# A change to a kernel

A Trainium2 kernel in Tile. Each change is traced through the code before it is run; then its result is given, and at the end why.

## The inputs

From the reference program:

~~~python
D_MODEL = 1024
BATCH = 1
SEQ = 512
DEPTH = 2
N_MIXERS = 3
BLOCK = 128
ROPE_THETA = 500000.0
ROPE_FRAC = 4
EPS = 1e-6
NEG_INF = -1e30
A_HEADS = 8
A_QK_DIM = 128
A_ROPE_DIM = A_QK_DIM // ROPE_FRAC
A_NOPE_DIM = A_QK_DIM - A_ROPE_DIM
A_V_DIM = 128
A_KV_RANK = 256
IDX_HEADS = 16
IDX_DIM = 64
TOPK_MAX = 256
B_HEADS = 16
B_KV_HEADS = 4
B_HEAD_DIM = 64
B_WINDOW = 128
C_HEADS = 8
C_HEAD_DIM = 128
C_BRANCHES = ((128, 1), (512, 4), (2048, 16))
MEM_LEN = 256
MEM_HEADS = 4
MEM_HEAD_DIM = 64
MEM_WIDTH = MEM_HEADS * MEM_HEAD_DIM
D_FF = 2816
CONV_WIDTH = 3
MIX_WIDTH = 1024
OUT_IN = MIX_WIDTH + MEM_WIDTH
A_SPLITS = (A_HEADS * A_QK_DIM, A_KV_RANK, A_ROPE_DIM, IDX_HEADS * IDX_DIM, IDX_DIM, IDX_HEADS, MEM_WIDTH)
B_SPLITS = (B_HEADS * B_HEAD_DIM, B_KV_HEADS * B_HEAD_DIM, B_KV_HEADS * B_HEAD_DIM, MEM_WIDTH)
C_SPLITS = (C_HEADS * C_HEAD_DIM, C_HEADS * C_HEAD_DIM, C_HEADS * C_HEAD_DIM, MEM_WIDTH)
N_A = len(range(0, DEPTH, N_MIXERS))
EXPAND = 2
def setup_inputs(seed=0):
    out = dict(first_inputs(seed))
    for name, value in second_inputs(seed + 1).items():
        if name != "x":
            out[name + "_2"] = value
    return out
def setup_inputs(seed=0):
    import zlib
    import numpy as np
    out = dict(_drawn_inputs(seed))
    spreads = {}
    factors = {'g_mem': 8.0,
     'a_kv_norm': 6.797,
     'b_sinks': 5.94,
     'f_conv_b': 2.875,
     'a_norm_2': 5.295,
     'kv_norm_2': 64.0,
     'cmp_pos_k_2': 58.858,
     'cmp_pos_v_2': 30.176,
     'b_norm_2': 64.0,
     'final_norm_2': 29.799,
     'g_ffn': 3.87}
    for name, (base, spread) in spreads.items():
        noise = np.random.default_rng([zlib.crc32(name.encode()), seed]).standard_normal(out[name].shape)
        drawn = base * np.exp(spread * noise) if base else spread * noise
        out[name] = __import__('jax').numpy.asarray(drawn.astype(out[name].dtype))
    for name, factor in factors.items():
        out[name] = (out[name] * factor).astype(out[name].dtype)
    return out
~~~

## The kernel

This version passes the check below. Parts that the changes do not touch are left out, as marked.

~~~python
from contextlib import ExitStack, contextmanager
import numpy as np
import concourse.bass as bass
import concourse.tile as tile
from concourse import mybir
from concourse._compat import with_exitstack
F32 = mybir.dt.float32
FR = mybir.dt.float32r
I32 = mybir.dt.int32
AF = mybir.ActivationFunctionType
ALU = mybir.AluOpType
AX = mybir.AxisListType
PSUM = bass.MemoryType.PSUM
S = 512
# ... lines 15 to 29 left out
):
    _COLS[_name] = (_n, _w)
    _n += _w
NPAR = _n
ROW_OFF = [0, 128, 384, 768]
PT_OFF = [0, 512, 1024, 896]
WAIT = object()
LOADED = object()
class Queue:
    def __init__(self, kern):
        self.kern = kern
        self.tasks, self.sides = [], []
    def aside(self, gen, name=None):
        self.sides.append([gen, name, 0])
    def add(self, gen, name=None):
        self.tasks.append([gen, name, 0])
    def advance(self, task):
        r = next(task[0])
        if r is LOADED:
            task[2] = 1
            return self.advance(task)
        task[2] += 1
        return r
    def ahead(self):
        if len(self.tasks) > 1 and self.tasks[0][2] > 3 and not self.tasks[1][2] and self.kern.wlive < self.kern.wmax:
            self.tasks[1][2] = 1
            r = next(self.tasks[1][0])
            assert r is LOADED or r is WAIT
    def step(self):
        for task in list(self.sides):
            try:
                self.advance(task)
            except StopIteration:
                self.sides.remove(task)
        for n, task in enumerate(self.tasks[:2]):
            try:
                if self.advance(task) is not WAIT:
                    self.ahead()
                    return True
            except StopIteration:
                self.tasks.pop(n)
                return True
        return False
    def fill(self, n):
        while n > 0 and self.tasks and self.step():
            n -= 1
    def until(self, name):
        n = 0
        while any(t[1] == name for t in self.tasks + self.sides):
            n = 0 if self.step() else n + 1
            assert n < 100
    def drain(self):
        n = 0
        while self.tasks or self.sides:
            n = 0 if self.step() else n + 1
            assert n < 100
def run(gen):
    for _ in gen:
        pass
def pipeline(heads, skew, queue, fill):
    n = len(heads)
    for i in range(-skew, n):
# ... lines 92 to 97 left out
        queue.fill(fill)
# ... lines 99 to 103 left out
class Kern:
    def __init__(self, ctx, tc, d, out, npg=51):
# ... lines 106 to 110 left out
        self.whp = pool("wh", 3)
        self.wlp = pool("wl", 3)
        self.smp = pool("sm", 24)
        self.ps_mm = pool("ps_mm", 2, space=PSUM)
        self.ps_s = pool("ps_s", 2, space=PSUM)
        self.ps_t = pool("ps_t", 2, space=PSUM)
        self.ps_o = pool("ps_o", 2, space=PSUM)
        self.wn = self.bn = 0
        self.wlive, self.wmax = 0, 3
# ... lines 120 to 132 left out
    def ysplit(self, src):
        hl = []
        for _ in range(2):
            hl.append(self.yp.tile([128, S], FR, tag="y", name="y") if self.yfree else self.page(FR))
# ... lines 137 to 139 left out
    def page(self, dt=F32):
        return self.pgp.tile([128, S], dt, tag="pg", name="pg")
    def sm(self, n, dt=F32):
        t = self.smp.tile([128, 16], dt, tag="sm", name="sm")
        return t[:, 0:n]
    def mmt(self):
        return self.ps_mm.tile([128, S], F32, tag="mm", name="mm")
    def anyb(self):
        self.bn += 1
        return (self.mmt, self.tt, self.ot)[self.bn % 3]()
    def st(self):
        return self.ps_s.tile([128, S], F32, tag="s", name="s")
    def tt(self):
        return self.ps_t.tile([128, S], F32, tag="t", name="t")
    def ot(self):
        return self.ps_o.tile([128, S], F32, tag="o", name="o")
# ... lines 156 to 158 left out
    def split(self, src, hi, lo, he="A", le="V"):
        nc = self.nc
        if he == "A":
            nc.scalar.copy(out=hi, in_=src)
# ... lines 163 to 166 left out
    def mul(self, out, a, b, e="V"):
        (self.nc.vector if e == "V" else self.nc.gpsimd).tensor_tensor(out=out, in0=a, in1=b, op=ALU.mult)
    def add(self, out, a, b, e="V"):
        (self.nc.vector if e == "V" else self.nc.gpsimd).tensor_tensor(out=out, in0=a, in1=b, op=ALU.add)
    def mm(self, out, lhsT, rhs, start, stop):
        self.nc.tensor.matmul(out=out, lhsT=lhsT, rhs=rhs, start=start, stop=stop)
    def mm3(self, out, lh, ll, rh, rl, start, stop):
        self.mm(out, lh, rh, start, False)
        self.mm(out, lh, rl, False, False)
        self.mm(out, ll, rh, False, stop)
    def wload(self, dram, c0, cn):
        nc = self.nc
        raw = self.wrp.tile([128, 1024], F32, tag="wr", name="wr")
        nc.sync.dma_start(out=raw[:, 0:cn], in_=dram[:, c0:c0 + cn])
        hi = self.whp.tile([128, 1024], FR, tag="wh", name="wh")
        lo = self.wlp.tile([128, 1024], FR, tag="wl", name="wl")
        self.wn += 1
        dve = self.lo_dve and self.wn % self.lo_dve == 0
        self.split(raw[:, 0:cn], hi[:, 0:cn], lo[:, 0:cn], "A", "V" if dve else "P")
        return hi, lo
    def proj(self, *args, **kw):
        run(self.proj_g(*args, **kw))
    def proj_g(self, ps, dram, rhs, M=128, chunk=8, K=None, first=0):
        K = (K or len(rhs)) - first
        n = -(-K // chunk)
        per = -(-K // n)
        ws = []
        def load():
            c0 = per * len(ws)
            ws.append(self.wload(dram, (first + c0) * M, (min(K, c0 + per) - c0) * M))
            self.wlive += 1
        for k in range(K):
            if k // per == len(ws):
                load()
                if k == 0:
                    yield LOADED
            while first + k >= len(rhs):
                yield WAIT
            wh, wl = ws[k // per]
            rh, rl = rhs[first + k]
            sl = slice((k % per) * M, (k % per + 1) * M)
            self.mm3(ps, wh[:, sl], wl[:, sl], rh, rl, k == 0, k == K - 1)
            if k % per == 2 and len(ws) < n and self.wlive < self.wmax:
                load()
            if k % per == per - 1 or k == K - 1:
                self.wlive -= 1
            yield
    def setup(self):
# ... lines 215 to 217 left out
        self.ident = const.tile([128, 128], F32, name="ident")
        nc.gpsimd.memset(self.ident, 1.0)
        nc.gpsimd.affine_select(out=self.ident, in_=self.ident, pattern=[[1, 128]], compare_op=ALU.is_equal,
                                fill=0.0, base=0, channel_multiplier=-1)
# ... lines 222 to 227 left out
        nc.gpsimd.affine_select(out=self.cmask[:, 384:512], in_=self.cmask[:, 384:512], pattern=[[-1, 128]],
                                compare_op=ALU.is_ge, fill=NEG, base=0, channel_multiplier=1)
        self.bmask = const.tile([128, 256], F32, name="bmask")
        nc.gpsimd.memset(self.bmask, 0.0)
        nc.gpsimd.affine_select(out=self.bmask, in_=self.bmask, pattern=[[-1, 256]],
                                compare_op=ALU.is_ge, fill=NEG, base=128, channel_multiplier=1)
        nc.gpsimd.affine_select(out=self.bmask, in_=self.bmask, pattern=[[1, 256]],
                                compare_op=ALU.is_ge, fill=NEG, base=-1, channel_multiplier=-1)
        self.kmask = const.tile([128, 4, 32], F32, name="kmask")
        nc.gpsimd.memset(self.kmask, 0.0)
        nc.gpsimd.affine_select(out=self.kmask, in_=self.kmask, pattern=[[128, 4], [-16, 32]],
                                compare_op=ALU.is_ge, fill=NEG, base=-31, channel_multiplier=1)
    def rope_angles(self, pos, both):
# ... lines 241 to 250 left out
        nc.vector.tensor_scalar(out=ang, in0=posf, scalar1=self.col("inv"), scalar2=None, op0=ALU.mult)
        yield
        for shift in (0.25, 0.0):
            k = self.page()
            nc.vector.tensor_scalar(out=k, in0=ang, scalar1=float(np.float32(1 / twopi)), scalar2=shift,
                                    op0=ALU.mult, op1=ALU.add)
# ... lines 257 to 260 left out
            for n, c in enumerate((c1, c2, c3)):
                nc.vector.scalar_tensor_tensor(out=r, in0=k, scalar=-c, in1=r if n else ang, op0=ALU.mult, op1=ALU.add)
# ... lines 263 to 266 left out
            both.append(r)
            yield
    def rope_sin(self, both):
        for r in both:
            self.nc.scalar.activation(out=r, in_=r, func=AF.Sin)
        self.nc.vector.tensor_scalar(out=both[1], in0=both[1], scalar1=self.col("sgn"), scalar2=None, op0=ALU.mult)
        return both
    def scaled_rows(self, cs, rb, r0, r1, e):
# ... lines 275 to 278 left out
        nc.scalar.copy(out=r[0][n0:n1], in_=rb[n0:n1])
        for o, t in zip(r, cs):
            self.mul(o[r0:r1], t[r0:r1], rb[r0:r1], e)
        return r
    def sq_add(self, acc, src, g=None, last=False):
        nc = self.nc
        sq = self.page()
        kw = {} if g is None else {"scale": g}
# ... lines 287 to 291 left out
    def ms_col(self, acc, nblk, scale, eps=EPS):
        nc = self.nc
        ps = self.st()
# ... lines 295 to 298 left out
        ms = self.sm(nblk)
        nc.vector.tensor_scalar(out=ms, in0=ps[:, 0:2 * nblk].rearrange("p (i two) -> p i two", two=2)[:, :, 0],
                                scalar1=scale, scalar2=eps, op0=ALU.mult, op1=ALU.add)
        return ms
    def rsqrt(self, ms):
        n = ms.shape[-1]
        rc = self.sm(n)
        self.nc.gpsimd.tensor_tensor(out=rc, in0=ms, in1=self.mhalf[:, 0:n], op=ALU.pow)
        return rc
    def bcast(self, rc):
        nc = self.nc
        n = rc.shape[-1]
        dg = self.page()
        dv = dg[:, 0:128 * n].rearrange("p (i t) -> p i t", i=n)
        self.mul(dv, self.ident[:, None, :].to_broadcast([128, n, 128]), rc.unsqueeze(2).to_broadcast([128, n, 128]))
        ps = self.st()
        self.mm(ps[:, 0:128 * n], self.ones, dg[:, 0:128 * n], True, True)
        rb = self.page()
        nc.scalar.copy(out=rb[:, 0:128 * n], in_=ps[:, 0:128 * n])
        return rb
    def stats(self, acc, nblk=4, scale=1.0 / D):
        rc = self.rsqrt(self.ms_col(acc, nblk, scale))
        return rc, self.bcast(rc)
    def stats_g(self, acc, n1, n2, nblk, scale, done):
        for _ in range(n1):
            yield WAIT
        rc = self.rsqrt(self.ms_col(acc, nblk, scale))
        for _ in range(n2):
            yield WAIT
        done(rc, self.bcast(rc))
    def norm_g(self, acc, r):
        yield from self.stats_g(acc, 0, 1, 4, 1.0 / D, lambda *a: r.extend(a))
    def opening(self, gens, stats, at=(10, 16)):
# ... lines 332 to 340 left out
    def gsplit(self, x, gname, k):
# ... lines 342 to 344 left out
        nc.scalar.activation(out=hi, in_=x, func=AF.Copy, scale=g)
        nc.vector.scalar_tensor_tensor(out=lo, in0=x, scalar=g, in1=hi.bitcast(F32), op0=ALU.mult, op1=ALU.subtract)
        return hi, lo
    def scaled(self, cs, rb, e="V"):
        r = []
        for t in cs:
            p = self.page()
            self.mul(p, t, rb, e)
            r.append(p)
        return r
    def rope(self, ps, cs, masks=(SWAP8,)):
        nc = self.nc
        C, Sn = cs
# ... lines 358 to 366 left out
    def stack2(self, q, le="V"):
# ... lines 368 to 370 left out
        nc.scalar.copy(out=s0[0:64], in_=q[0:64])
        nc.scalar.copy(out=s1[64:128], in_=q[64:128])
# ... lines 373 to 375 left out
    def rep_split(self, k, r0, hi, lo, le="V"):
# ... lines 377 to 379 left out
        nc.scalar.copy(out=hi[r0:r0 + 64], in_=src)
        nc.scalar.copy(out=hi[o:o + 64], in_=src)
# ... lines 382 to 384 left out
    def score64(self, ps, qs, blk, kh, kl):
        t = slice(128 * blk, 128 * blk + 128)
        self.mm(ps, qs[:, t], kh, True, False)
        self.mm(ps, qs[:, t], kl, False, True)
    def normalise(self, row, r4, segs, e):
        nc = self.nc
        for i, (o, n) in enumerate(segs):
# ... lines 392 to 394 left out
            else:
                nc.vector.tensor_scalar(out=row[:, o:o + n], in0=row[:, o:o + n], scalar1=r, scalar2=None, op0=ALU.mult)
    def transpose_rows(self, row, banks):
# ... lines 398 to 400 left out
        at = 0
        for blocks in banks:
            ps = self.tt()
            for b, o in enumerate(blocks):
                nc.tensor.transpose(out=ps[:, 128 * b:128 * b + 128], in_=row[:, o:o + 128], identity=self.ident)
# ... lines 406 to 412 left out
    def causal_head(self, score, masks, scale, values, gate=None):
        nc = self.nc
        st = {}
        def scores():
            row = st["row"] = self.rowp.tile([128, 1280], F32, tag="row", name="row")
            m4, l4 = self.sm(4), self.sm(4)
            for i in range(4):
# ... lines 420 to 422 left out
                nc.vector.tensor_tensor_reduce(
                    out=row[:, ROW_OFF[i]:ROW_OFF[i] + n], in0=ps[:, 0:n], in1=masks[i], scale=1.0, scalar=-3e38,
                    op0=ALU.add, op1=ALU.max, accum_out=m4[:, i:i + 1])
            nm = self.sm(4)
            nc.vector.tensor_scalar(out=nm, in0=m4, scalar1=-scale, scalar2=None, op0=ALU.mult)
            for i in range(4):
                seg = row[:, ROW_OFF[i]:ROW_OFF[i] + 128 * (i + 1)]
                nc.scalar.activation(out=seg, in_=seg, func=AF.Exp, scale=scale, bias=nm[:, i:i + 1],
                                     accum_out=l4[:, i:i + 1])
            st["l4"] = l4
        def finish():
            row, l4, r4 = st["row"], st["l4"], self.sm(4)
            nc.vector.tensor_scalar(out=r4, in0=l4, scalar1=1e-30, scalar2=None, op0=ALU.max)
            nc.vector.reciprocal(out=r4, in_=r4)
            if gate is not None:
                self.mul(r4, r4, gate)
            self.normalise(row, r4, [(ROW_OFF[i], 128 * (i + 1)) for i in range(4)], "P")
        def transpose():
            st["t"] = self.transpose_rows(st["row"], self.CAUSAL_BANKS)
# ... lines 442 to 447 left out
    def causal_blocks(self, vs, th, tl):
# ... lines 449 to 452 left out
        self.nc.scalar.copy(out=tmp[0:64], in_=o[64:128])
# ... lines 454 to 471 left out
        hl = []
# ... lines 473 to 485 left out
    def mem_kv(self, layer, done, each):
# ... lines 487 to 498 left out
        vs = [self.page(FR) for _ in range(2)]
        chunks = [self.wload(self.d["w_mem_v"][layer], 1024 * c, 1024) for c in range(2)]
        self.wlive += 2
        yield LOADED
        for b in range(2):
            ps = self.anyb()
            t = slice(128 * b, 128 * b + 128)
            for kk in range(8):
                wh, wl = chunks[kk // 4]
                xh, xl = self.mem_hl[kk]
                w = slice(256 * (kk % 4), 256 * (kk % 4) + 256)
                self.mm3(ps[:, 0:256], xh[:, t], xl[:, t], wh[:, w], wl[:, w], kk == 0, kk == 7)
                if kk == 7:
                    self.wlive -= 1
                yield
            v = vs[b].rearrange("p (h two d) -> p h two d", h=4, two=2)
            src = ps[:, 0:256].rearrange("p (h d) -> p h d", h=4)
            rc = self.mem_rc[:, b:b + 1]
            nc.scalar.activation(out=v[:, :, 0, :], in_=src, func=AF.Copy, scale=rc)
            nc.vector.scalar_tensor_tensor(out=v[:, :, 1, :], in0=src, scalar=rc, in1=v[:, :, 0, :].bitcast(F32),
                                           op0=ALU.mult, op1=ALU.subtract)
            each()
        done(kh, kl, vs)
    def mem_heads(self, qm, kv, out):
        nc = self.nc
        scale = 64 ** -0.5
        kh, kl, vs = kv
        ops = {}
        def head(h):
            t, a = divmod(h, 2)
            sl = slice(256 * a, 256 * a + 256)
            st = {}
            def scores():
                row = st["row"] = self.rowp.tile([128, 1280], F32, tag="row", name="row")
                m4, nm = self.sm(4), self.sm(4)
                l4 = st["l4"] = self.sm(4)
                for b in range(2):
# ... lines 536 to 540 left out
                    nc.vector.tensor_scalar(out=nm[:, 2 * b:2 * b + 2], in0=m4[:, 2 * b:2 * b + 2], scalar1=-scale,
                                            scalar2=None, op0=ALU.mult)
                    for c in range(2):
                        i = 2 * b + c
                        nc.scalar.activation(out=row[:, 256 * i:256 * i + 256], in_=ps[:, 256 * c:256 * c + 256],
                                             func=AF.Exp, scale=scale, bias=nm[:, i:i + 1], accum_out=l4[:, i:i + 1])
            def finish():
                r4 = self.sm(4)
                nc.vector.reciprocal(out=r4, in_=st["l4"])
                self.normalise(st["row"], r4, [(256 * i, 256) for i in range(4)], "P")
            def transpose():
                st["t"] = self.transpose_rows(st["row"], [[256 * i + 128 * j for i in range(4)] for j in range(2)])
            def values():
                th, tl = st["t"]
                o = self.ot()
                self.pv64(o, [(vs[j].rearrange("p (h d) -> p h d", h=4)[:, h, :], th[:, 512 * j:512 * j + 512],
# ... lines 557 to 560 left out
                if a == 1:
                    out.append(self.fsplit(ops[t]))
            return Head(scores, finish, transpose, values)
        return [head(h) for h in range(4)]
    def out_proj(self, queue, dram, rhs, K, x, gname=None, g2=None, cut=0):
        r = {"x": [], "hl": [], "acc": None, "acc2": None}
        part = {}
        def early(m):
            xm = x(m)
            ps = self.mmt()
            yield from self.proj_g(ps, dram[m], rhs, K=cut)
            part[m] = self.page()
            self.add(part[m], ps, xm)
        def task(m):
            xm = part[m] if cut else x(m)
            ps = self.mmt()
            yield from self.proj_g(ps, dram[m], rhs, K=K, first=cut)
            xn = self.page()
            self.add(xn, ps, xm)
            r["x"].append(xn)
            if gname is not None:
                r["hl"].append(self.gsplit(xn, gname, m))
# ... lines 583 to 591 left out
    def mixer_a(self, x, g, pos, put, out_g):
        nc, d = self.nc, self.d
        scale = 128 ** -0.5
        w = d["a_w_in"]
        hl, accs = [], [None, None]
        def first_task(t, bank):
            ps = pst[t] = bank()
            yield from self.proj_g(ps, w[t], hl, K=8)
        banks = [self.mmt, self.tt, self.ot, self.tt, self.ot, self.mmt, self.tt, self.ot, self.mmt]
        queue = Queue(self)
# ... lines 602 to 606 left out
        for m in range(8):
            xm = xs[m]
            hl.append(self.gsplit(xm, g, m))
# ... lines 610 to 631 left out
        rc, rb = norm
# ... lines 633 to 644 left out
        wt = self.tt()
        for i in range(4):
            nc.tensor.transpose(out=wt[:, 128 * i:128 * i + 128], in_=kt[:, 128 * i:128 * i + 128], identity=self.ident)
        widx = self.const.tile([128, 4, 16], F32, name="widx")
        nc.vector.tensor_scalar(out=widx, in0=wt.rearrange("p (i c) -> p i c", i=4)[:, :, 80:96],
                                scalar1=float(np.float32(1024 ** -0.5)), scalar2=None, op0=ALU.mult)
        accs = [None] + [self.page() for _ in range(3)]
        def indexer(h):
            t, a = divmod(h, 2)
            for i in range(1, 4):
# ... lines 655 to 660 left out
                if h == 0:
                    nc.vector.tensor_scalar(out=accs[i][:, 0:n], in0=r[:, 0:n], scalar1=wc, scalar2=None, op0=ALU.mult)
                else:
                    nc.vector.scalar_tensor_tensor(out=accs[i][:, 0:n], in0=r[:, 0:n], scalar=wc, in1=accs[i][:, 0:n],
                                                   op0=ALU.mult, op1=ALU.add)
# ... lines 666 to 672 left out
        def rounds(n):
            for _ in range(min(n, left[0])):
                for i in range(1, 4):
                    m8 = self.sm(8)
# ... lines 677 to 680 left out
                if not left[0]:
                    for i in range(1, 4):
                        a = accs[i][:, 0:128 * (i + 1)]
                        nc.vector.tensor_scalar(out=a, in0=a, scalar1=TAKEN, scalar2=NEG, op0=ALU.not_equal, op1=ALU.mult)
        craw, cacc, kvm, chl = [], [], [], []
        def c_task(t):
            ps = self.anyb()
            for n, p in enumerate(self.proj_g(ps, w[17 + t], hl)):
# ... lines 689 to 693 left out
            craw.append(c)
            cacc.append(self.sq_add(None, c))
            if t == 1:
                queue.aside(self.stats_g(cacc, 4, 16, 4, 1.0 / 256, c_norm), "c")
                queue.aside(self.mem_norm(), "mn")
        def c_norm(rc, crb):
            for t in range(2):
                cn = self.page()
                nc.vector.scalar_tensor_tensor(out=cn, in0=craw[t], scalar=self.col("a_kv_norm", t), in1=crb, op0=ALU.mult, op1=ALU.mult)
                chl.append(self.fsplit(cn))
        qm, qa, kk, vh = [], {}, {}, {}
        def qm_task(t):
            ps = self.anyb()
            yield from self.proj_g(ps, w[19 + t], hl)
# ... lines 708 to 710 left out
            qm.append(self.stack2(q))
        def q_task(t):
            ps = self.anyb()
            yield from self.proj_g(ps, w[9 + t], hl)
            rounds(1)
            qa[t] = self.fsplit(self.rope(ps, cs32, (SWAP16,)), "P")
        def v_task(hg):
            wh, wl = self.wload(d["a_w_uv"], 1024 * hg, 1024)
            self.wlive += 1
            yield LOADED
            for b in range(4):
                ps = self.anyb()
                t = slice(128 * b, 128 * b + 128)
                for k in range(2):
                    c = slice(512 * k, 512 * k + 512)
                    self.mm3(ps, chl[k][0][:, t], chl[k][1][:, t], wh[:, c], wl[:, c], k == 0, k == 1)
                    yield
                vh[hg, b] = self.fsplit(ps)
            self.wlive -= 1
        def k_task(hg):
            ukh, ukl = self.wload(d["a_w_uk"], 768 * hg, 768)
            self.wlive += 1
            yield LOADED
            for hh in range(4):
                h = 4 * hg + hh
                ps = self.mmt()
                for k in range(2):
                    c = slice((2 * hh + k) * 96, (2 * hh + k) * 96 + 96)
                    self.mm3(ps[0:96], ukh[:, c], ukl[:, c], chl[k][0], chl[k][1], k == 0, k == 1)
# ... lines 740 to 745 left out
            self.wlive -= 1
# ... lines 747 to 756 left out
        queue.until(3)
# ... lines 758 to 760 left out
        for t in range(8):
            indexer(2 * t)
            rotate(t + 2)
            if t < 4:
                queue.until(t + 4)
            else:
                queue.fill(8)
            indexer(2 * t + 1)
            stack(t + 2)
        for i in range(1, 4):
            sl = accs[i][:, 128 * i:128 * i + 128]
            nc.gpsimd.affine_select(out=sl, in_=sl, pattern=[[-1, 128]], compare_op=ALU.is_ge, fill=FILL, base=0,
# ... lines 773 to 776 left out
        def head(h):
            hg, hh = divmod(h, 4)
            def score(sp, i, n):
                while h not in kk:
                    assert queue.step()
                t = slice(128 * i, 128 * i + 128)
# ... lines 783 to 787 left out
            def values(th, tl):
                o = self.ot()
                c = slice(128 * hh, 128 * hh + 128)
                for j in range(4):
                    q = slice(PT_OFF[j], PT_OFF[j] + 512 - 128 * j)
                    v = vh[hg, j]
                    self.mm3(o[:, 128 * j:512], v[0][:, c], v[1][:, c], th[:, q], tl[:, q], j == 0, j == 3)
                rhs.append(self.fsplit(o))
            return self.causal_head(score, masks, scale, values)
        queue.until("v")
# ... lines 798 to 801 left out
        queue.fill(4)
        pipeline(self.mem_heads(qm, kvm, rhs) + [head(h) for h in range(8)], 3, queue, 5.3)
        queue.drain()
        return res
    def mixer_b(self, x, hl, stats, cs16, kv1, out_g):
        nc, d = self.nc, self.d
        scale = 64 ** -0.5
# ... lines 809 to 812 left out
        self.opening([self.proj_g(pss[t], w[8 + t], hl) for t in range(2)], stats(norm), (8, 13))
        rc, rb = norm
        cs16 = self.scaled_rows(cs16, rb, 0, 96, "V")
        vs = []
        queue = Queue(self)
        qm, qb, rhs = [], {}, []
        def qm_task(t):
            ps = self.anyb()
            yield from self.proj_g(ps, w[10 + t], hl)
            q = self.page()
            self.mul(q, ps, rb)
            qm.append(self.stack2(q))
        def k_rope(t):
            k = self.rope(pss[t], cs16)
            for a in range(2):
                h, l = self.page(FR), self.page(FR)
                self.rep_split(k, 64 * a, h, l)
                kh.append(h)
                kl.append(l)
        def q_task(t):
            ps = self.anyb() if t < 2 else self.mmt()
            yield from self.proj_g(ps, w[t], hl)
            qb[t] = self.stack2(self.rope(ps, cs16), "P")
        ops = {}
        def head(h):
            t, a = divmod(h, 2)
# ... lines 839 to 843 left out
            def scores():
# ... lines 845 to 847 left out
                m4, nm = self.sm(4), self.sm(4)
                l4, e4 = st["l"] = self.sm(4), self.sm(4)
                for i in range(4):
# ... lines 851 to 854 left out
                    nc.vector.tensor_tensor_reduce(
                        out=row[:, off[i]:off[i] + n], in0=sp[:, 0:n], in1=self.bmask[:, 256 - n:256], scale=1.0, scalar=-3e38,
                        op0=ALU.add, op1=ALU.max, accum_out=m4[:, i:i + 1])
                nc.vector.tensor_scalar(out=nm, in0=m4, scalar1=scale, scalar2=sink, op0=ALU.mult, op1=ALU.max)
                nc.vector.tensor_scalar(out=nm, in0=nm, scalar1=-1.0, scalar2=None, op0=ALU.mult)
                nc.scalar.activation(out=e4, in_=nm, func=AF.Exp, bias=sink)
                for i in range(4):
                    seg = row[:, off[i]:off[i] + width[i]]
                    nc.scalar.activation(out=seg, in_=seg, func=AF.Exp, scale=scale, bias=nm[:, i:i + 1], accum_out=l4[:, i:i + 1])
            def finish():
                l4, e4 = st["l"]
                r4 = self.sm(4)
# ... lines 867 to 869 left out
            def transpose():
                blk = lambda j, i: off[i] + (0 if i == 0 else 128 * (j - i + 1))
                st["t"] = self.transpose_rows(st["row"], [[blk(0, 0), blk(0, 1), blk(2, 2), blk(2, 3)],
                                                          [blk(1, 1), blk(1, 2), blk(3, 3)]])
            def values():
                th, tl = st["t"]
                o = self.ot()
                v = lambda j: vs[j].rearrange("p (g d) -> p g d", g=4)[:, g, :]
                self.pv64(o, [(v(j), th[:, at:at + n], tl[:, at:at + n], 128 * j, n)
                              for j, at, n in ((0, 0, 256), (2, 256, 256), (1, 512, 256), (3, 768, 128))], True, True)
                if a == 0:
                    ops[t] = self.page()
                self.o_add(ops[t][64 * a:64 * a + 64], o)
                if a == 1:
                    rhs.append(self.fsplit(ops[t]))
            return Head(scores, finish, transpose, values)
        for t in range(2):
            queue.add(qm_task(t), "qm")
        k_rope(0)
        queue.fill(8)
        k_rope(1)
        queue.add(self.nat_v(d["b_w_v"], hl, rc, 4, vs), "v")
        for t in range(8):
            queue.add(q_task(t), "q%d" % t)
        queue.until("v")
        queue.until("q0")
        queue.until("q1")
        res = self.out_proj(queue, d["b_w_out"], rhs, 10, x, out_g, cut=6)
        pipeline(self.mem_heads(qm, kv1, rhs) + [head(h) for h in range(16)], 3, queue, 5)
        queue.drain()
        return res
    def nat_v(self, dram, hl, rc, ng, outs):
        nc = self.nc
        N = 64 * ng
        per = 1024 // N
        chunks = [self.wload(dram, 1024 * c, 1024) for c in range(8 // per)]
        self.wlive += len(chunks)
        yield LOADED
        for b in range(4):
            ps = self.anyb()
            t = slice(128 * b, 128 * b + 128)
            for k in range(8):
                wh, wl = chunks[k // per]
                c = slice(N * (k % per), N * (k % per) + N)
                self.mm3(ps[:, 0:N], hl[k][0][:, t], hl[k][1][:, t], wh[:, c], wl[:, c], k == 0, k == 7)
                yield
            vp = self.page(FR)
            v = vp.rearrange("p (g two d) -> p g two d", g=ng, two=2)
            src = ps[:, 0:N].rearrange("p (g d) -> p g d", g=ng)
            r = rc[:, b:b + 1]
            nc.scalar.activation(out=v[:, :, 0, :], in_=src, func=AF.Copy, scale=r)
            nc.vector.scalar_tensor_tensor(out=v[:, :, 1, :], in0=src, scalar=r, in1=v[:, :, 0, :].bitcast(F32),
                                           op0=ALU.mult, op1=ALU.subtract)
            outs.append(vp)
        self.wlive -= len(chunks)
    def conv3(self, dst, src, w, e="V"):
        nc = self.nc
        nc.vector.scalar_tensor_tensor(out=dst[:, 1:S], in0=src[:, 0:S - 1], scalar=w(1), in1=dst[:, 1:S], op0=ALU.mult, op1=ALU.add)
        nc.vector.scalar_tensor_tensor(out=dst[:, 2:S], in0=src[:, 0:S - 2], scalar=w(0), in1=dst[:, 2:S], op0=ALU.mult, op1=ALU.add)
    def ffn(self, layer, x, hl, stats, out_g, g2=None):
# ... lines 930 to 934 left out
        self.opening([self.proj_g(pss[n], w[t], hl) for n, t in enumerate((0, 22, 1))], stats(norm))
        rb = norm[1]
        for j in range(22):
# ... lines 938 to 944 left out
            nc.vector.tensor_scalar(out=t, in0=a, scalar1=cw(2), scalar2=self.col(f"fcb{layer}", j), op0=ALU.mult, op1=ALU.add)
# ... lines 946 to 951 left out
            y.append(self.ysplit(t))
        queue = Queue(self)
        res = self.out_proj(queue, d["f_w_down"][layer], y, 22, x, out_g, g2=g2)
        queue.drain()
        return res
    def short_conv(self, x, hl, stats, out_g):
# ... lines 958 to 962 left out
        self.opening([self.proj_g(pss[n], w[t], hl) for n, t in enumerate((16, 32, 48, 0))], stats(norm))
        rb, rb2 = norm
        for j in range(16):
# ... lines 966 to 975 left out
            nc.vector.tensor_scalar(out=t, in0=c, scalar1=cw(2), scalar2=None, op0=ALU.mult)
# ... lines 977 to 987 left out
            y.append(self.ysplit(t))
        queue = Queue(self)
        res = self.out_proj(queue, d["s_w_out"], y, 16, x, out_g)
        queue.drain()
        return res
    def windows(self, r, a_ps, rb):
        nc = self.nc
        nc.vector.memset(r[:, :, 511:544], 0.0)
        for a in range(2):
            p = slice(64 * a, 64 * a + 64)
            self.mul(r[0:64, a, 0:512], a_ps[p], rb[p])
            self.mul(r[64:128, a, 0:511], a_ps[p, 1:512], rb[p, 1:512])
    def blocks(self, name, r):
        pos = self.col("pos_" + name, 0, 16)
        blk = []
        for pa in range(4):
            f = self.page()
            for t in range(2):
                out = f.rearrange("p (a g n) -> p g a n", a=4, g=4)[:, 2 * t:2 * t + 2]
                for a in range(2):
                    v = r[t][:, a, 8 * pa:8 * pa + 512].rearrange("p (n s) -> p s n", s=16)[:, 0:8:2, :]
                    self.add(out[:, a], v, pos[:, 4 * pa:4 * pa + 4].unsqueeze(2).to_broadcast([128, 4, 32]))
            blk.append(self.fsplit(f))
# ... lines 1011 to 1031 stand in the diff
    def nsa(self, x_at, hl, hb, stats, cs16, out_g):
        nc, d = self.nc, self.d
        scale = 64 ** -0.5
        w = d["w_kv"]
        kch = self.nsap.tile([128, 4, 64], FR, name="kch")
        kcl = self.nsap.tile([128, 4, 64], FR, name="kcl")
        for t in (kch, kcl):
            nc.vector.memset(t.bitcast(F32), 0.0)
        vc = self.nsap.tile([64, 2, 4, 128], FR, name="vc")
        nc.vector.memset(vc.bitcast(F32), 0.0)
        queue = Queue(self)
        ks = [([], []), ([], [])]
        vs = [[], []]
        norm, wk, wv, hid = [], [], [], {"k": [], "v": []}
        def windows_task(t, r):
            ps = self.anyb()
            yield from self.proj_g(ps, w[t], hl)
            self.windows(r[t % 2], ps, rb)
            if t == 3:
                blk["v"].extend(self.blocks("v", wv))
        def key_task(b, t):
            ps = self.anyb()
            yield from self.proj_g(ps, w[4 + 2 * b + t], hl)
            k = self.rope(ps, scs)
            kh, kl = ks[b]
            for a in range(2):
                h, l = self.page(FR), self.page(FR)
                self.rep_split(k, 64 * a, h, l)
                kh.append(h)
                kl.append(l)
        def key_out():
            hs = []
            for m in range(2):
                hh, hlo = self.page(FR), self.page(FR)
                self.split(hid["k"][m][:, 0:128], hh[:, 0:128], hlo[:, 0:128])
                hs.append((hh, hlo))
            wh, wl = self.wload(d["cmp_w2_k"], 0, 256)
            yield LOADED
            for _ in range(6):
                yield WAIT
            ps = self.anyb()
            for m in range(2):
                c = slice(128 * m, 128 * m + 128)
                self.mm3(ps[:, 0:128], wh[:, c], wl[:, c], hs[m][0][:, 0:128], hs[m][1][:, 0:128], m == 0, m == 1)
            for a in range(2):
                p = slice(64 * a, 64 * a + 64)
                src = ps[p, 0:128].rearrange("p (g n) -> p g n", g=4)
                self.split(src, kch[p, :, 32 * a:32 * a + 32], kcl[p, :, 32 * a:32 * a + 32])
        def value_out():
            hr = []
            for m in range(2):
                hh, hlo = self.page(FR), self.page(FR)
                src = hid["v"][m][:, 0:128].rearrange("p (g n) -> p g n", g=4).unsqueeze(2).to_broadcast([128, 4, 2, 32])
                o4 = lambda t: t[:, 0:256].rearrange("p (g r n) -> p g r n", g=4, r=2)
                nc.vector.tensor_copy(out=o4(hh), in_=src)
                nc.vector.tensor_tensor(out=o4(hlo), in0=src, in1=o4(hh.bitcast(F32)), op=ALU.subtract)
                hr.append((hh, hlo))
            wh, wl = self.wload(d["cmp_w2_v"], 0, 128)
            yield LOADED
            for _ in range(6):
                yield WAIT
            ps = self.anyb()
            for g in range(4):
                for m in range(2):
                    c = slice(64 * g, 64 * g + 64)
                    self.mm3(ps[0:64, 64 * g:64 * g + 64], hr[m][0][:, c], hr[m][1][:, c], wh[:, 64 * m:64 * m + 64],
                             wl[:, 64 * m:64 * m + 64], m == 0, m == 1)
            for a in range(2):
                p = slice(32 * a, 32 * a + 32)
                self.split(ps[p, 0:256].rearrange("p (g d) -> p g d", g=4), vc[p, a, :, 0:64], vc[p, a, :, 64:128])
        with self.tc.tile_pool(name="cmp", bufs=2) as cmpp:
            for r in (wk, wv):
                r += [cmpp.tile([128, 2, 544], F32, tag="cr", name="cr") for _ in range(2)]
            pss = [self.anyb() for _ in range(2)]
            self.opening([self.proj_g(pss[t], w[t], hl) for t in range(2)], stats(norm), (8, 13))
            rc, rb = norm
            scs = self.scaled(cs16, rb, "P")
            blk = {"v": []}
            for t in range(2, 4):
                queue.add(windows_task(t, wv), "w")
            for t in range(2):
# ... lines 1113 to 1150 stand in the diff
                ps = self.mmt()
                yield from self.proj_g(ps, w[t], hl)
                qf = self.page()
                self.mul(qf, ps, rb)
                u = self.fsplit(qf, "P")
                sh = self.page()
                nc.vector.stream_shuffle(out=sh, in_=qf, mask=SWAP8)
                self.mul(sh, sh, cs16[1])
                qr = self.page()
                self.mul(qr, qf, cs16[0])
                self.add(qr, qr, sh)
                qs[t] = u, self.stack2(qr)
            def z_task(t):
                ps = self.mmt()
                yield from self.proj_g(ps, w[8 + t], hl)
# ... lines 1166 to 1168 left out
                nc.scalar.activation(out=th, in_=z, func=AF.Tanh, scale=0.5)
                nc.vector.scalar_tensor_tensor(out=z, in0=th, scalar=1.0, in1=z, op0=ALU.add, op1=ALU.mult)
                zs[t] = z
            def cmp_pair(t):
                g = t // 2
                st = {}
                def scores():
# ... lines 1176 to 1179 left out
                    for i in range(4):
                        ti = slice(128 * i, 128 * i + 128)
                        self.mm3(sp[:, 64 * i:64 * i + 64], uh[:, ti], ul[:, ti], kch[:, g, :], kcl[:, g, :], True, True)
# ... lines 1183 to 1186 left out
                    m8, l8 = self.sm(8), self.sm(8)
# ... lines 1188 to 1191 left out
                    nc.scalar.activation(out=e[:, 0:256], in_=e[:, 0:256], func=AF.Exp, scale=scale)
                    st["l8"] = l8
                def finish():
# ... lines 1195 to 1200 left out
                    self.mul(lv, lv, gate.rearrange("p (h b) i -> p b i h", b=3)[:, 0, :, 2 * t:2 * t + 2])
                    self.mul(e8, e8, l8.unsqueeze(2).to_broadcast([128, 8, 32]))
                def transpose():
                    e = st["e"]
                    tp = self.tt()
                    for i in range(4):
                        nc.tensor.transpose(out=tp[0:64, 128 * i:128 * i + 128], in_=e[:, 64 * i:64 * i + 64], identity=self.ident)
                    ch, cl = self.page(FR), self.page(FR)
                    self.split(tp[0:64], ch[0:64], cl[0:64])
                    os_[t] = ch, cl
                return Head(scores, finish, transpose, lambda: None)
            def branch(h, br):
                t, a = divmod(h, 2)
# ... lines 1214 to 1217 left out
                def values(th, tl):
                    if br == 0:
                        o = ops[h] = self.ot()
                        ch, cl = os_[t]
                        self.mm(o, vc[:, a, g, :], ch[0:64], True, False)
                        self.mm(o, vc[:, a, g, :], cl[0:64], False, False)
                    o = ops[h]
                    v = [vs[br][j].rearrange("p (g d) -> p g d", g=4)[:, g, :] for j in range(4)]
                    self.pv64(o, self.causal_blocks(v, th, tl), False, br == 1)
                    if br == 1:
                        if a == 0:
                            ops["y", t] = self.page()
                        op = ops["y", t]
                        self.o_add(op[64 * a:64 * a + 64], o)
                        if a == 1:
                            while t not in zs:
                                assert queue.step()
# ... lines 1235 to 1241 stand in the diff
                    queue.add(z_task(t - 1), "z")
# ... lines 1243 to 1249 stand in the diff
            return res
@with_exitstack
def model(ctx, tc, d, out, upto=None):
    nc = tc.nc
    K = Kern(ctx, tc, d, out)
    dram = ctx.enter_context(tc.tile_pool(name="dram", bufs=1, space=bass.MemoryType.DRAM))
    got = {}
    def put(name, pages):
        t = dram.tile([128, len(pages), S], F32, name=name)
        for n, p in enumerate(pages):
# ... lines 1260 to 1277 left out
        x, hl, acc = three(K.mixer_a(x_in, "g_mix0", pos, put, "g_ffn0"))
# ... lines 1279 to 1283 left out
        x, hl, acc = three(K.ffn(0, x, hl, lambda r, a=acc: K.norm_g(a, r), "g_mix1"))
# ... lines 1285 to 1289 left out
        x, hl, acc = three(K.mixer_b(x, hl, lambda r, a=acc: K.norm_g(a, r), [tabs(0), tabs(1)], (kv1[0:2], kv1[2:4], kv1[4:6]), "g_ffn1"))
# ... lines 1291 to 1297 left out
    x, hl, acc, acc2 = (res[k] for k in ("x", "hl", "acc", "acc2"))
    x3 = []
    def stats4(r):
# ... lines 1301 to 1313 left out
        for m in range(8):
            p = K.page()
            nc.scalar.activation(out=p, in_=x[m], func=AF.Copy, scale=K.col("g_final", m))
            K.mul(p, p, rb1, "P")
            x3.append(p)
        x3[:] = [put("x3", x3)]
    with K.more_pages(22):
        x, hl, acc = three(K.short_conv(lambda m: x3[0](m), hl, stats4, "kv_norm"))
# ... lines 1322 to 1324 left out
    with K.attention():
        cs = [K.page(), K.page()]
        for n in range(2):
            nc.sync.dma_start(out=cs[n], in_=d["rope2"][n])
        x, _, acc = three(K.nsa(back, hl, lambda: [K.gsplit(back(m), "b_norm", m) for m in range(8)],
                               lambda r, a=acc: K.norm_g(a, r), cs, None))
# ... lines 1331 to 1333 left out
    for m in range(8):
        p = K.page()
        nc.scalar.activation(out=p, in_=x[m], func=AF.Copy, scale=K.col("final_norm", m))
        xg.append(p)
# ... lines 1338 to 1354 left out
def _arrays(i):
# ... lines 1356 to 1414 left out
    d["b_w_v"] = _mov(v)
# ... lines 1416 to 1424 left out
    d["w_kv_v"] = np.stack([_mov(kv[:, 3]), _mov(kv[:, 5])])
# ... lines 1426 to 1432 left out
    d["n_w_gate"] = _stat(w[:, 1024:1072], 48)[0]
    d["n_w_out"] = _stat(i["b_w_out_2"][0])
    return d
def kernel(**inputs):
    import concourse.bacc as _bacc
    from concourse.bass_utils import run_bass_kernel_spmd as _run
# ... lines 1439 to 1446 left out
~~~

## The check

Each version is built for the chip and then run in the instruction-level simulator with its race detector on. The run must end, and the outputs must be finite and agree with the reference within bounds. A version can fail by a data race, a semaphore race, a deadlock, NaN or inf, wrong values, a read of memory that it has not written, or a refusal by the build. The simulator fills memory that was never written with NaN and refuses most reads of bytes that still belong to an earlier tile. Tile gives a tile its slot at its first write; tiles of one tag take their slots in the order in which the code first writes them, while other ready work may be reordered; a deadlock over slots is found when the kernel is built.

## Change 1, to the kernel above

~~~diff
--- before.py
+++ after.py
@@ -1011,21 +1011,30 @@
         return blk
     def hidden(self, name, blk, hid):
         nc = self.nc
+        ws = []
+        def load():
+            m, c = divmod(len(ws), 2)
+            ws.append(self.wload(self.d["cmp_w1_" + name][m], 1024 * c, 1024))
+            self.wlive += 1
         for m in range(2):
             ps = self.anyb()
-            for c in range(2):
-                wh, wl = self.wload(self.d["cmp_w1_" + name][m], 1024 * c, 1024)
-                self.wlive += 1
-                if m == 0 and c == 0:
+            for a in range(16):
+                n = 2 * m + a // 8
+                if n == len(ws):
+                    load()
+                if m == 0 and a == 0:
                     yield LOADED
-                for k in range(8):
-                    a = 8 * c + k
-                    bh, bl = blk[a // 4]
-                    cs = slice(128 * (a % 4), 128 * (a % 4) + 128)
-                    self.mm3(ps[:, 0:128], wh[:, 128 * k:128 * k + 128], wl[:, 128 * k:128 * k + 128], bh[:, cs], bl[:, cs], a == 0, a == 15)
-                    if k % 2:
-                        yield
-                self.wlive -= 1
+                wh, wl = ws[n]
+                bh, bl = blk[a // 4]
+                cs = slice(128 * (a % 4), 128 * (a % 4) + 128)
+                k = slice(128 * (a % 8), 128 * (a % 8) + 128)
+                self.mm3(ps[:, 0:128], wh[:, k], wl[:, k], bh[:, cs], bl[:, cs], a == 0, a == 15)
+                if a % 8 == 7:
+                    self.wlive -= 1
+                elif a % 8 > 2 and len(ws) == n + 1 and n < 3 and self.wlive < self.wmax:
+                    load()
+                if a % 2:
+                    yield
             hg = self.page()
             nc.scalar.activation(out=hg[:, 0:128], in_=ps[:, 0:128], func=AF.Gelu_apprx_tanh)
             hid.append(hg)
@@ -1113,38 +1122,25 @@
                 self.windows(wk[t], pss[t], rb)
             queue.fill(6)
             blk["k"] = self.blocks("k", wk)
-            for t in range(2):
-                queue.add(key_task(0, t))
-            queue.add(self.hidden("k", blk["k"], hid["k"]), "hk")
-            for t in range(2):
-                queue.add(key_task(1, t))
+            for b in range(2):
+                for t in range(2):
+                    queue.add(key_task(b, t), "k")
+            queue.until("w")
+            queue.aside(self.hidden("k", blk["k"], hid["k"]), "hk")
             queue.until("hk")
-            queue.add(key_out(), "kc")
-            queue.until("w")
-            queue.add(self.hidden("v", blk["v"], hid["v"]), "hv")
-            queue.add(self.nat_v(d["w_kv_v"][0], hl, rc, 4, vs[0]), "v")
-            queue.add(self.nat_v(d["w_kv_v"][1], hl, rc, 4, vs[1]), "v")
+            queue.aside(key_out(), "kc")
+            queue.until("k")
+            queue.aside(self.hidden("v", blk["v"], hid["v"]), "hv")
+            for b in range(2):
+                queue.add(self.nat_v(d["w_kv_v"][b], hl, rc, 4, vs[b]), "v")
+            queue.until("kc")
             queue.until("hv")
-            queue.add(value_out(), "vc")
+            queue.aside(value_out(), "vc")
             queue.until("v")
             hl = hb()
         with self.more_pages(3):
             w = d["n_w_in"]
             ps = self.anyb()
-            gates = self.proj_g(ps[0:48], d["n_w_gate"], hl, M=48)
-            queue.add(gates)
-            queue.drain()
-            gf = self.page()
-            nc.scalar.copy(out=gf[0:48], in_=ps[0:48])
-            gp = self.tt()
-            for i in range(4):
-                nc.tensor.transpose(out=gp[:, 48 * i:48 * i + 48], in_=gf[0:48, 128 * i:128 * i + 128], identity=self.ident[0:48, 0:48])
-            hrc = self.sm(4)
-            nc.vector.tensor_scalar(out=hrc, in0=rc, scalar1=0.5, scalar2=None, op0=ALU.mult)
-            gate = self.nsap.tile([128, 48, 4], F32, name="gate")
-            for i in range(4):
-                nc.scalar.activation(out=gate[:, :, i], in_=gp[:, 48 * i:48 * i + 48], func=AF.Tanh, scale=hrc[:, i:i + 1])
-            nc.vector.tensor_scalar(out=gate, in0=gate, scalar1=0.25, scalar2=0.25, op0=ALU.mult, op1=ALU.add)
             masks = [self.cmask[:, 384 - 128 * i:512] for i in range(4)]
             y, qs, zs, ops, os_ = [], {}, {}, {}, {}
             def q_task(t):
@@ -1235,7 +1231,13 @@
                             self.mul(op, op, zs[t])
                             y.append(self.ysplit(op))
                 return self.causal_head(score, masks, scale, values, gate[:, 3 * h + 1 + br, :])
+            def gate_task():
+                yield from self.proj_g(ps[0:48], d["n_w_gate"], hl, M=48)
+                nc.scalar.copy(out=gf[0:48], in_=ps[0:48])
+            gf = self.page()
+            gate = self.nsap.tile([128, 48, 4], F32, name="gate")
             heads = []
+            queue.add(gate_task(), "g")
             for t in range(8):
                 queue.add(q_task(t), "q")
                 if t:
@@ -1243,7 +1245,18 @@
                 heads.append(cmp_pair(t))
                 heads += [branch(2 * t + a, br) for a in range(2) for br in range(2)]
             queue.add(z_task(7), "z")
-            queue.fill(16)
+            queue.until("g")
+            queue.until("vc")
+            queue.fill(6)
+            gp = self.tt()
+            for i in range(4):
+                nc.tensor.transpose(out=gp[:, 48 * i:48 * i + 48], in_=gf[0:48, 128 * i:128 * i + 128], identity=self.ident[0:48, 0:48])
+            hrc = self.sm(4)
+            nc.vector.tensor_scalar(out=hrc, in0=rc, scalar1=0.5, scalar2=None, op0=ALU.mult)
+            for i in range(4):
+                nc.scalar.activation(out=gate[:, :, i], in_=gp[:, 48 * i:48 * i + 48], func=AF.Tanh, scale=hrc[:, i:i + 1])
+            nc.vector.tensor_scalar(out=gate, in0=gate, scalar1=0.25, scalar2=0.25, op0=ALU.mult, op1=ALU.add)
+            queue.fill(10)
             res = self.out_proj(queue, d["n_w_out"], y, 8, x_at, out_g, cut=4)
             pipeline(heads, 3, queue, 3.7)
             queue.drain()
~~~

### Trace

1. The diff, in order.
   - `hidden`: weights go through a `ws` list with preload. Tags `wr`/`wh`/`wl`, one PSUM bank per `m`, counter `wlive`.
   - Key phase: four `key_task`s named "k". `hidden("k")` and `key_out` become sides.
   - Value phase: `hidden("v")` becomes a side that runs beside two `nat_v` tasks. `value_out` becomes a side too.
   - Gate block: removed from before `q_task`, its projection is now `gate_task`, named "g".
   - Later hunk: `until("g")`, `until("vc")`, then the transposes, `hrc` and the tanh that fill `gate`, before `pipeline`.

2. `hidden` indices. `n = 2 * m + a // 8` takes 0 (m=0, a=0..7), 1 (a=8..15), 2 and 3. `load` computes `divmod(len(ws), 2)`, giving (0,0), (0,1), (1,0), (1,1), the same four weight chunks as before. At m=0, a=8 the slice `k` restarts at 0 and `bh` is `blk[2]`. At the last trip a=15, m=1, n=3, `blk[3]` and columns 896:1024 are used. Start at `a == 0` and stop at `a == 15` bracket one group per bank. Four increments of `wlive` meet four decrements. The arithmetic closes.

3. Are the `blk` inputs written in time? `until("w")` now precedes the k hidden layer, and `windows_task(3)` extends `blk["v"]` before it ends. `blk["k"]` is assigned before its use. Closed by those lines.

4. Key phase. `hidden` yields 16 times after `LOADED` and ends on its 17th advance. Each key task yields 8 times and ends on its ninth step, so one key task has ended when "hk" ends. `key_out` is then a side with six `WAIT`s, and the remaining key tasks give it about 19 steps, which is enough. At `until("k")` the task list is empty, and "kc" is already gone. Weight loads of key tasks are one each (K=8, one chunk), so each task holds one slot, and all are returned: `wlive` is 0.

5. Value phase, by hand. `hidden("v")` is a side, here H; the two `nat_v` are A and B. For `ng=4`, `N=256`, `per=4`, so each loads `8 // per` = 2 chunks in one go. `until("kc")` makes no step. In `until("hv")`:
   - Step 1: H loads ws[0], `wlive` 1, and does a=0,1. A loads 2 chunks, `wlive` 3, counter 2.
   - Step 2: H does a=2,3; `self.wlive < self.wmax` is 3 < 3, so no preload. A's counter is 3.
   - Step 3: H does a=4,5. A's counter is 4; `ahead` tests 3 < 3, so nothing.
   - Step 4: H does a=6,7, and `if a % 8 == 7: self.wlive -= 1` gives 2. A's counter is 5. `ahead` now sees counter above 3, B not started, 2 < 3, and calls B, which loads two chunks: `wlive` 4.
   - Step 5: H has a=8, n=1 and `len(ws)` is 1, so `load()` runs with no test: `wlive` 5.

6. Is that only a counter that overshoots, or a cycle? The order of first writes on tag `wh` is H0, A0, A1, B0, B1, H1. `pool("wh", 3)` gives three slots. H0, A0, A1 fill them. B0 takes H0's slot after H's eight steps of a=0..7. B1 needs the next release. A0 and A1 are read in every one of A's four `b` trips (`chunks[k // per]`), so A0's slot comes free only when A's b=3 products are done. H1 is behind B1 in the tag's order. So H cannot pass a=8 before A reaches b=3.

7. Can A reach b=3 without H? `anyb` calls in order, three tags with two buffers each: c0 = H m=0 and c1 = A b=0 at step 1; at step 9 the side goes first, so c2 = H m=1, then c3 = A b=1; c4 = A b=2 at step 17. H ends at step 17 and `value_out` starts at step 18 and, after six `WAIT`s, takes c5 at step 24. A b=3 takes c6 at step 25. c6 has the tag of c0 and c3, both slots of which are held.
   - c0 is held by H m=0 until its Gelu reads it, after a=15, which needs H1.
   - c3 is released once A's b=1 page `vp` is written.

8. Can `vp` be written? All pages share the tag "pg". At step 9 the code writes `hg = self.page()` of H first (side before task), and A's b=0 `vp` after it. First writes keep code order, so `vp` for b=0, and that for b=1, come after `hg`, whose first write is the Gelu of c0, which needs H1's weights. So c3 is not released either.

9. Closing the chain: H1 waits behind B1; B1 waits for A0's release; A0 waits for A b=3; A b=3 waits for a bank in c0/c3's tag; both wait for the Gelu of H m=0; that waits for H1. Free reordering of ready work does not help, because every link is a slot, the first-write order of a tag or a read of data not yet there. Had `value_out` not taken c5, A b=3 would have the tag of c2, first written by H m=1, and the cycle would also stand.

10. Did the earlier version have this? There `hidden` was tasks[0]; A was loaded ahead to `wlive` 3, H stepped 3 → 2 → 3, and A became active only after H ended. B could go ahead during A to `wlive` 4, but B1 then waited only on A, whose four trips depended on no weight behind B1. The new interleaving adds the dependency.

11. Remaining places. `gate` is read as `gate[:, 3 * h + 1 + br, :]` at build of the heads, only as a view; its tanh writes are emitted before `pipeline`, where `finish` reads it. `gf[0:48]` is copied from PSUM by ScalarE before the TensorE transposes; `until("g")` orders emission. `value_out` is ended by `until("vc")` before heads read `vc`. In the gate block PSUM is read by ScalarE and written by TensorE only, legal per the Trainium skill's PSUM page. `ps` for the gate is taken early but first written by its own task. These close.

12. Left-out lines: the body of `pool`, and `attention`, which could resize pools; the printed constructor says three `wh` slots with `wmax` 3. On the printed lines the slot cycle of steps 5 to 9 is fixed by the emission order, not by timing, and would be met while the kernel is built. The forecast is a deadlock over slots.

Verdict before the run: it deadlocks (chance of passing: 9 in 100).

### Result

The version deadlocked.

~~~text
DeadlockException: Deadlock detected!
Tile wh_14386 (needed by I-14388, InstTensorCopy from kernel.py::162) is waiting for a slot of tag 'wh' (without tag= or offset=, a tile's tag is its name) of pool 'wh' (bufs=3); all of that tag's slots are held by wh_14337, wh_14343, wh_14380.
Tile wr_14481 (needed by I-14482, InstDMACopy from kernel.py::180) is waiting for a slot of tag 'wr' (without tag= or offset=, a tile's tag is its name) of pool 'wr' (bufs=3); all of that tag's slots are held by wr_14384, wr_14390, wr_14435.
Tile t_14599 (needed by I-14600, InstMatmult from kernel.py::172) is waiting for a slot of tag 't' (without tag= or offset=, a tile's tag is its name) of pool 'ps_t' (bufs=2); all of that tag's slots are held by t_14322, t_14450.
Tile o_14627 (needed by I-14628, InstMatmult from kernel.py::172) is waiting for a slot of tag 'o' (without tag= or offset=, a tile's tag is its name) of pool 'ps_o' (bufs=2); all of that tag's slots are held by o_14347, o_14528.
If the tiles on a line above must be live at the same time, raise bufs= for their tag or give some of them another tag.
  line 1456, in kernel: with tile.TileContext(nc) as tc:
~~~

## Trying a fix

Steps 4 to 9 found it: `wh_14386` is B1; its three holders are A0, A1 and B0. `t_14322` is H's first bank, `t_14599` A's last. `ahead` asks for one free weight, but `nat_v` takes two, so its guard must count both chunks.

~~~diff
--- before.py
+++ after.py
@@ -903,4 +903,6 @@
         N = 64 * ng
         per = 1024 // N
+        while self.wlive + 8 // per > self.wmax:
+            yield WAIT
         chunks = [self.wload(dram, 1024 * c, 1024) for c in range(8 // per)]
         self.wlive += len(chunks)
~~~

A starts at 1 + 2 = 3. B's early call sees 2 + 2 > 3 and returns WAIT, which `ahead` accepts, so H1 takes H0's slot. B loads after A ends. The uncounted load of `value_out` is then the third beside A. In `mixer_b` the test is likely 1 + 2, so nothing waits. A later fault in the gate block or a shortage of pages could still show; that leaves a moderate risk. Chance of passing: 84 in 100.

The patched version passed the check.

The pass confirms that the cycle came from the second `nat_v` loading too early. The patch cures the fault for the check and leaves the change whole; the patched version was not run on a chip. It gives up that early load. The test also stands in `mixer_b`, where on the printed lines it sees 1 + 2 and makes nothing wait; no run tried it there alone. `mem_kv` loads two chunks with no such test, and `key_out` and `value_out` load without counting in `wlive`.

## Why change 1 failed

Tiles of one tag are first written in code order, as the stated check says, so a load that is emitted early stands in front of every later one on its tag. Where the work that has to free its slots depends on a load behind it on that tag, a test before such a load should therefore ask for all the slots that it takes. Before the change, `hidden` was itself the task in front of both `nat_v` tasks, so the second could not load before it ended.

On a chip. The build stops while the instructions are being ordered, so no program exists and nothing reaches a chip.

The trace in hindsight. Steps 5 to 9 decided it, and the message bears them out: the `wh` order of step 6 and the bank of step 7. One slip in step 6: "H's eight steps of a=0..7" are eight trips of the loop in four queue steps, as step 5 counts them. Step 12's doubt about resized pools is settled for this place: the message gives bufs=3 for `wh` and 2 for the PSUM tags 't' and 'o'. The message does not name step 8's page-order link, but the held `o_14347` fits it. The alternative in step 9, without `value_out` taking a bank, was not run.

To carry over. When a generator that loads weights on demand moves from the task list to a side, list the first writes of each tag across all interleaved generators, and check that a load-ahead test counts all the slots the next task takes at once, not just one.
